# A change to a kernel

A Trainium2 kernel in Tile. Each change is traced through the code before it is run; then its result is given, and at the end why.

## The inputs

From the reference program:

~~~python
D_MODEL = 1024
BATCH = 1
SEQ = 1024
DEPTH = 1
DEC_BATCH = 8
DEC_SEQ = 8
PAST_LEN = 8192
PAGE_SIZE = 128
N_META = 16
D_RNN = D_MODEL
LRU_BLOCKS = 8
LRU_BLOCK = D_RNN // LRU_BLOCKS
CONV_W = 4
LRU_C = 8.0
HG_HEADS = 8
HG_DK = 128
HG_DV = D_MODEL // HG_HEADS
D_HG_K = HG_HEADS * HG_DK
D_HG_V = HG_HEADS * HG_DV
HG_CHUNK = 32
D_FF = 4 * D_MODEL
EPS = 1e-6
COL_WIDTHS = (D_RNN, D_RNN, D_HG_K, D_HG_K, D_HG_V, D_HG_V, D_MODEL, D_MODEL)
D_IN = D_RNN * 2 + D_HG_K * 2 + D_HG_V * 2 + D_MODEL * 2
kernel_name = 'hybrid_rglru_hgrn2_meta_decode_step'
_drawn_inputs = setup_inputs
def setup_inputs(seed: int = 0) -> dict:
    key = jax.random.key(seed)
    ks = jax.random.split(key, 24)
    nrm = jax.random.normal
    f32 = jnp.float32
    u = jax.random.uniform(ks[13], (DEPTH, D_RNN), f32, 0.9, 0.999) ** (1.0 / LRU_C)
    return {
        'x_prompt': nrm(ks[0], (BATCH, SEQ, D_MODEL), f32),
        'x_sample': nrm(ks[1], (DEC_BATCH, DEC_SEQ, D_MODEL), f32),
        'state_conv': nrm(ks[2], (DEPTH, DEC_BATCH, CONV_W - 1, D_RNN), f32),
        'state_rglru': nrm(ks[3], (DEPTH, DEC_BATCH, D_RNN), f32),
        'state_hgrn': 0.5 * nrm(ks[4], (DEPTH, DEC_BATCH, HG_HEADS, HG_DK, HG_DV), f32),
        'meta_tokens': nrm(ks[5], (N_META, D_MODEL), f32),
        'norm_gains': 1.0 + 0.05 * nrm(ks[6], (DEPTH, 4, D_MODEL), f32),
        'w_in': nrm(ks[7], (DEPTH, D_MODEL, D_IN), f32) * D_MODEL ** -0.5,
        'conv_w': nrm(ks[8], (DEPTH, CONV_W, D_RNN), f32) * CONV_W ** -0.5,
        'conv_b': 0.02 * nrm(ks[9], (DEPTH, D_RNN), f32),
        'rg_w': nrm(ks[10], (DEPTH, LRU_BLOCKS, LRU_BLOCK, LRU_BLOCK), f32) * LRU_BLOCK ** -0.5,
        'rg_b': 0.02 * nrm(ks[11], (DEPTH, D_RNN), f32),
        'ig_w': nrm(ks[12], (DEPTH, LRU_BLOCKS, LRU_BLOCK, LRU_BLOCK), f32) * LRU_BLOCK ** -0.5,
        'ig_b': 0.02 * nrm(ks[14], (DEPTH, D_RNN), f32),
        'lru_lambda': jnp.log(u) - jnp.log1p(-u),
        'hgrn_lb': 0.5 * nrm(ks[15], (DEPTH + 1, D_HG_K), f32),
        'hgrn_gnorm': 1.0 + 0.05 * nrm(ks[16], (DEPTH, D_HG_V), f32),
        'w_branch_a': nrm(ks[17], (DEPTH, D_RNN, D_MODEL), f32) * D_RNN ** -0.5,
        'w_branch_b': nrm(ks[18], (DEPTH, D_HG_V, D_MODEL), f32) * D_HG_V ** -0.5,
        'w_out': nrm(ks[19], (DEPTH, D_MODEL, D_MODEL), f32) * D_MODEL ** -0.5,
        'w_up': nrm(ks[20], (DEPTH, D_MODEL, D_FF), f32) * D_MODEL ** -0.5,
        'w_down': nrm(ks[21], (DEPTH, D_FF, D_MODEL), f32) * D_FF ** -0.5,
    }
def setup_inputs(seed=0):
    import zlib
    import numpy as np
    out = dict(_drawn_inputs(seed))
    spreads = {}
    factors = {'rg_b': 8.0, 'ig_b': 8.0}
    for name, (base, spread) in spreads.items():
        noise = np.random.default_rng([zlib.crc32(name.encode()), seed]).standard_normal(out[name].shape)
        drawn = base * np.exp(spread * noise) if base else spread * noise
        out[name] = __import__('jax').numpy.asarray(drawn.astype(out[name].dtype))
    for name, factor in factors.items():
        out[name] = (out[name] * factor).astype(out[name].dtype)
    return out
~~~

## The kernel

This version passes the check below. Parts that the changes do not touch are left out, as marked.

~~~python
import math
from contextlib import ExitStack
import concourse.bass as bass
from concourse import mybir
from concourse._compat import with_exitstack
F32 = mybir.dt.float32
F16 = mybir.dt.float16
U8 = mybir.dt.uint8
AF = mybir.ActivationFunctionType
OP = mybir.AluOpType
PSUM = bass.MemoryType.PSUM
DRAM = bass.MemoryType.DRAM
P = 128
# ... lines 14 to 17 left out
NPR = NM + NP_
NB = 8
LS = 8
T = NPR + NB * LS
TO = T - NM
HT = T // 2
CT = HT // 2
HW = TO // 2
CQ = HW // 2
UW = 3 + NPR + NB * (3 + LS)
CW = UW - 3
# ... lines 29 to 42 left out
(P_CW, P_CB, P_RB, P_IB, P_LAM, P_LB0, P_LB1, P_GN, P_G0, P_G1, P_G2, P_G3) = (
    0, 4, 5, 6, 7, 8, 9, 10, 11, 12, 13, 14)
NPAR = 15
U_, G_, Q_, FG, I_, OG, MA, MB = (8 * i for i in range(8))
PLAIN = [FG, Q_] + [I_ + h for h in range(8)]
HPAIRS = []
for _h in range(0, 7):
    if _h % 2 == 0:
        HPAIRS += [(OG + _h, FG + _h + 1), (Q_ + _h + 1, OG + _h + 1)]
    else:
        HPAIRS += [(FG + _h + 1, Q_ + _h + 1)]
GPAIRS = [(MB + 2 * i, MB + 2 * i + 1) for i in range(4)] + [(MA + 2 * i, MA + 2 * i + 1) for i in range(4)]
UPAIRS = [(U_ + h, G_ + h) for h in range(8)]
LSEQ = ["u0", "u1", "u2", "u3", "u4", "u5", "u6", "u7", "g3", "g4", "g5", "g6", "g7"]
@with_exitstack
def layer_kernel(ctx, tc, xT, w_pl, w_pr, w_o, w_up, w_dn, gw, par, sconv, slru, shg,
                 cident, cmask, crow, yT, o_conv, o_h, o_sp, o_ss):
    nc = tc.nc
    ACT, DVE, POOL, PE = nc.scalar, nc.vector, nc.gpsimd, nc.tensor
    def sbuf(c, name, bufs=1, side="left", fine=True):
# ... lines 63 to 69 stand in the diff
    psd = psum_ctx.enter_context(tc.tile_pool(name="psd", bufs=1, space=PSUM))
    psh = psum_ctx.enter_context(tc.tile_pool(name="psh", bufs=2, space=PSUM))
    dram = ctx.enter_context(tc.tile_pool(name="dram", bufs=1, space=DRAM))
    cnt = [0]
    def nm(s):
        cnt[0] += 1
        return f"{s}_{cnt[0]}"
    def bank(tag="h"):
        return psh.tile([P, 512], F32, tag=tag, name=nm("ph"))
    dtags = ["d0", "d1", "d2", "d3"]
    def dtile(tag):
        return psd.tile([P, 512], F32, tag=tag, name=nm("pd"))
    def dbank():
        dtags.append(dtags.pop(0))
        return dtile(dtags[-1])
    def drain(g):
        for _ in g:
            pass
    def advance(g, n):
# ... lines 89 to 98 stand in the diff
        add_unit("pl", w_pl[npl])
        npl += 1
    def add_pair():
        nonlocal npr
        add_unit("pr", w_pr[npr])
        npr += 1
    for _ in range(4):
        add_plain()
    for h in range(0, 7):
        if h % 2 == 0:
            add_pair()
        add_pair()
        if h:
            add_plain()
    for _ in range(16):
        add_pair()
    for i in range(8):
        add_pair()
        if i >= 4:
            for j in range(2):
                add_unit("wo", w_o[2 * (i - 4) + j])
    for g in range(NG):
        for src in (w_up, w_dn):
            for i in range(4):
                add_unit("pr", src[4 * g + i])
    st = {"raw": 0, "unit": 0}
    rawq = []
    def raw_dma():
        if st["raw"] < len(raws):
            t = wst.tile([P, 2, 512], F32, tag="ws", name=nm("ws"))
            nc.sync.dma_start(t, raws[st["raw"]])
            st["raw"] += 1
            rawq.append(t)
    def raw_get():
# ... lines 133 to 138 stand in the diff
        hi, lo = dst
        if len(src.shape) == 2:
            src = src.rearrange("p (k c) -> p k c", c=P)
# ... lines 142 to 151 stand in the diff
        def gen_plain():
            t0 = raw_get()
            ops[0] = w_split(t0[:, 0], next(slot))
            yield
            ops[1] = w_split(t0[:, 1], next(slot))
            raw_dma()
        def gen_wo():
            t0 = raw_get()
            w_split(t0.rearrange("p b (k c) -> p (b k) c", c=P), next(slot))
# ... lines 161 to 190 stand in the diff
        cur["ops"], cur["gen"] = prep(**kw)
    def take(**kw):
        drain(cur["gen"])
        ops = cur["ops"]
        begin(**kw)
        return ops
    def wadv(n):
        advance(cur["gen"], n)
    class BG:
        def __init__(self):
            self.q = []
            self.wait = 0.0
        def add(self, g):
            self.q.append(g)
        def advance(self):
            try:
                r = next(self.q[0])
                self.wait += 1.0 if r is None else r
            except StopIteration:
                self.q.pop(0)
# ... lines 211 to 216 left out
        def drain(self, left=0):
# ... lines 218 to 226 left out
            PE.matmul(o, h[:, k, :], bl[:, k, c0:c0 + w], start=False, stop=False, skip_group_check=not first)
            PE.matmul(o, l[:, k, :], bh[:, k, c0:c0 + w], start=False, stop=(k == nk - 1),
                      skip_group_check=not first)
    def pair(ops, B, c0, w, s0, s1, tk):
        t4, t3, t1, t2 = dtags
        dtags[:] = [t2, t3, t4, t1]
        U = uvp.tile([P, 2, CT], F32, tag="U", name=nm("U"))
        u, v = U[:, 0, :w], U[:, 1, :w]
        b4 = dtile(t4)[:, :w]
        prod(b4, ops["S1"], B(3), 4, c0, w, True)
        ACT.activation(v, b4, AF.Copy)
        tk(0)
        b3 = dtile(t3)[:, :w]
        prod(b3, ops["S3"], B(5), 4, c0, w, True)
        DVE.tensor_tensor(v, v, b3, op=OP.add)
        tk(1)
        b1 = dtile(t1)[:, :w]
        prod(b1, ops["A11"], B(0), 4, c0, w, True)
        ACT.activation(u, b1, AF.Copy)
# ... lines 246 to 258 stand in the diff
        tk(6)
    def dopair(B, s0, s1, cw, tk):
        ops = take()
        for c in range(2):
            def tk_(i):
                if (c == 0 and i in (1, 2, 4, 6)) or c == 1:
                    wadv(1)
                tk()
            pair(ops, B, c * cw, cw, s0, s1, tk_)
    class Slab:
        def __init__(self, dst, post):
            self.d, self.post = dst, post
# ... lines 271 to 283 stand in the diff
            return t.rearrange("p (e t) -> p e t", e=2)[:, :, c0:c0 + w]
        h = t.shape[-1] // 2
        return t[:, e * h + c0:e * h + c0 + w]
    def whole(t):
        return lambda c0, w: part(t, None, c0, w)
    def etile(e, w, n=CT):
        t = etp.tile([P, 2, CT], F32, tag="et", name=nm("et"))
        return t[:, :, :w] if e is None else t[:, e, :w]
    def slab_f(h, F, ZZ):
        def post(d, s, e, c0, w):
            ACT.activation(d, s, AF.Tanh, scale=0.5 / KAP)
            ACT.activation(part(ZZ[:, 1, :], e, c0, w), d, AF.Identity, scale=nhk[:, h:h + 1], bias=hk[:, h:h + 1])
            ACT.activation(d, d, AF.Identity, scale=hl[:, h:h + 1], bias=hp[:, h:h + 1])
        return Slab(whole(F), post)
    def slab_silu(dst):
        def post(d, s, e, c0, w):
            t1 = etile(e, w)
            ACT.activation(t1, s, AF.Tanh, scale=0.5 / KAP)
            DVE.scalar_tensor_tensor(d, t1, 1.0, s, op0=OP.add, op1=OP.mult)
        return Slab(whole(dst), post)
    def slab_g(gm):
        def post(d, s, e, c0, w):
            t1 = etile(e, w)
            ACT.activation(t1, s, AF.Square, scale=1.0 / KAP)
            DVE.scalar_tensor_tensor(t1, t1, 1.0 / GC, s, op0=OP.add, op1=OP.mult)
            ACT.activation(t1, t1, AF.Tanh, scale=GS * GC / KAP)
            DVE.scalar_tensor_tensor(d, t1, 1.0, s, op0=OP.add, op1=OP.mult)
        return Slab(whole(gm), post)
    class SlabU:
        def __init__(self, up, sv):
            self.up, self.sv = up, sv
        def one(self, e, c0, w, a, b=None):
            t0 = e * HT + c0
            n = min(w, NPR - t0)
# ... lines 318 to 328 stand in the diff
        return Slab(whole(t), post)
    def slab_branch(t, done=None):
        def post(d, s, e, c0, w):
            th = part(t, e, c0, w)
            DVE.scalar_tensor_tensor(th, th, 1.0, s, op0=OP.add, op1=OP.mult)
            if done:
                done(th, e, c0, w)
        return Slab(lambda c0, w: etile(None, w), post)
    def rs_mm(sq, starts, ps):
        for i, s in enumerate(starts):
            PE.matmul(ps[:, i:i + 1], sq[:, s:s + P], ones, start=True, stop=True)
    def rs_pow(ps, n, pool, bias):
        t = pool.tile([P, n], F32, tag="st", name=nm("st"))
        DVE.tensor_scalar(t, ps[:, :n], bias, None, op0=OP.add)
        rs = pool.tile([P, n], F32, tag="rs", name=nm("rs"))
        POOL.tensor_tensor(rs, t, mhalf[:, :n], op=OP.pow)
        return rs
    def rs_bcast(rs, items, ps):
        for i, skip, n, off in items:
            PE.matmul(ps[:, off:off + n], rs[:, i:i + 1].to_broadcast([P, P]), ident[:, skip:skip + n],
                      start=True, stop=True)
    def chunk_tiles(w):
        starts, items = [], []
        o = 0
        while o < w:
            n = min(P, w - o)
            s = o if n == P else w - P
            items.append((len(starts), P - n, n, o))
            starts.append(s)
# ... lines 358 to 360 left out
    etp = sbuf(xnctx, "etp", 2)
    xnp = sbuf(xnctx, "xnp")
# ... lines 363 to 372 left out
    hg = sbuf(hctx1, "hg")
    hz = sbuf(hctx1, "hz", 2, "right")
    xs = {}
    def x_load(n):
# ... lines 377 to 380 left out
        else:
            for tag in {0: ("V", "S0"), 2: ("S", "A"), 3: ("Kt", "sq")}[n]:
                ts.append((hz if tag in ("A", "V") else hg).tile([P, 4, CT], F32, tag=tag, name=nm("xs")))
# ... lines 384 to 394 left out
    def norm_sq(n):
        q = []
        for i in range(2):
            pool, tag = (hg, ("HZh", "HZl")[i]) if n % 2 else (hz, "sg")
            t = pool.tile([P, 4, CT], F32, tag=tag, name=nm("nsq"))
            ACT.activation(t, xs[n][i], AF.Square)
            q.append(t)
        nst[n] = q
    def norm_add0(n):
        q = nst[n]
        (POOL if n else DVE).tensor_tensor(q[0], q[0], q[1], op=OP.add)
# ... lines 406 to 415 left out
    def norm_pow(n):
        nst[n] = rs_pow(nst[n], len(CTILES[0]), hg, D * EPS)
    def norm_bc(n):
        ps = bank()
        rs_bcast(nst[n], CTILES[1], ps)
        nst[n] = ps
    def norm_xn(n):
        c0, c1 = CHN[n], CHN[n] + CT
        def lo(j):
            src = xs[n][j // 2][:, 2 * (j % 2):2 * (j % 2) + 2]
            (POOL if n >= 2 and j % 2 == 0 else DVE).tensor_tensor(xl[:, 2 * j:2 * j + 2, c0:c1], src, xh[:, 2 * j:2 * j + 2, c0:c1], op=OP.subtract)
        for j in range(4):
            for k in (2 * j, 2 * j + 1):
                xk = xs[n][k // 4][:, k % 4]
                DVE.scalar_tensor_tensor(xk, xk, g0[:, k:k + 1], nst[n][:, :CT], op0=OP.mult, op1=OP.mult)
            src = xs[n][j // 2][:, 2 * (j % 2):2 * (j % 2) + 2]
            ACT.activation(xh[:, 2 * j:2 * j + 2, c0:c1], src, AF.Copy)
            if j:
                lo(j - 1)
            yield
        lo(3)
    def x_sums(n):
# ... lines 438 to 446 stand in the diff
        def flush():
# ... lines 448 to 460 stand in the diff
    ident = cst.tile([P, P], F32, name="ident")
    ones = cst.tile([P, 1], F32, name="ones")
    DVE.memset(ones, 1.0)
    warm = cst.tile([P, 1], F32, name="warm")
    x_load(0)
    ACT.activation(warm, ones, AF.Exp)
    raw_dma()
    nc.sync.dma_start(ident, cident)
    nc.sync.dma_start(pt, par)
    x_load(1)
    raw_dma()
    mhalf = cst.tile([P, 9], F32, name="mhalf")
    DVE.memset(mhalf, -0.5)
    sm = cst.tile([P, 16, 8], F32, name="sm")
    g0, hl, hp, hk, nhk, n4sp, p2sp, rbh, ibh, gnp, g1, g2, g3 = (sm[:, i, :] for i in range(13))
    cwk = cst.tile([P, 4, 8], F32, name="cwk")
    tmp8 = cst.tile([P, 12, 8], F32, name="tmp8")
    identk = cst.tile([P, P], F32, name="identk")
    DVE.tensor_scalar(g0, pt[:, P_G0, :], SX * math.sqrt(D), None, op0=OP.mult)
    l0, l1 = pt[:, P_LB0, :], pt[:, P_LB1, :]
    t = [tmp8[:, i, :] for i in range(12)]
    def params1():
        DVE.tensor_tensor(t[0], l0, l1, op=OP.max)
        DVE.tensor_tensor(t[1], l0, t[0], op=OP.subtract)
        DVE.tensor_tensor(t[2], l1, t[0], op=OP.subtract)
        ACT.activation(t[3], t[1], AF.Exp)
        ACT.activation(t[4], t[2], AF.Exp)
        DVE.tensor_tensor(t[5], t[3], t[4], op=OP.add)
        DVE.reciprocal(t[5], t[5])
        DVE.tensor_tensor(t[6], t[3], t[5], op=OP.mult)
        DVE.tensor_scalar(hl, t[6], -0.5, 0.5, op0=OP.mult, op1=OP.add)
        DVE.tensor_scalar(hp, t[6], 0.5, 0.5, op0=OP.mult, op1=OP.add)
        DVE.tensor_scalar(hk, hl, SKR, None, op0=OP.mult)
        DVE.tensor_scalar(nhk, hl, -SKR, None, op0=OP.mult)
        ACT.activation(t[7], lam, AF.Abs)
        ACT.activation(t[8], t[7], AF.Exp, scale=-1.0)
    lam = pt[:, P_LAM, :]
    def params2():
        DVE.tensor_scalar(t[9], t[8], 2.0, None, op0=OP.add)
        DVE.reciprocal(t[9], t[9])
        DVE.tensor_tensor(t[9], t[8], t[9], op=OP.mult)
        DVE.tensor_tensor(t[10], t[9], t[9], op=OP.mult)
# ... lines 503 to 507 left out
        DVE.tensor_tensor(t[11], t[11], t[9], op=OP.mult)
        DVE.tensor_scalar(t[0], lam, -1.0, 0.0, op0=OP.mult, op1=OP.max)
        DVE.scalar_tensor_tensor(t[0], t[11], 2.0, t[0], op0=OP.mult, op1=OP.add)
        DVE.tensor_scalar(n4sp, t[0], -4.0, None, op0=OP.mult)
        DVE.tensor_scalar(p2sp, t[0], 2.0, None, op0=OP.mult)
# ... lines 513 to 518 left out
    lm = hg.tile([P, 8, 64], U8, name="lm")
    rowm = hg.tile([P, 9], F32, name="rowm")
    QM = hg.tile([P, 9, 80], F32, name="QM")
    HZ = []
    def setup_h():
        HZ.extend(hg.tile([P, 2, T], F16, tag=n, name=n) for n in ("HZh", "HZl"))
        HZh, HZl = HZ
        nc.sync.dma_start(rowm, crow)
        DVE.tensor_scalar(identk, ident, 1.0 / SKR, None, op0=OP.mult)
        DVE.tensor_scalar(gnp, pt[:, P_GN, :], math.sqrt(P) / OK2, None, op0=OP.mult)
        POOL.tensor_copy(lm, lmf)
        POOL.memset(HZh[:, 1, :], 0.0)
        POOL.memset(HZl[:, 1, :], 0.0)
# ... lines 532 to 542 left out
    def levels(h):
# ... lines 544 to 546 left out
        A = hz.tile([P, 9, P], F32, tag="A", name=nm("A"))
# ... lines 548 to 552 left out
        def dosplit_lo(L):
            zv, hv, lv = (pairs(t, L, LW[L]) for t in (ZZ, HZh, HZl))
            DVE.tensor_tensor(lv, zv, hv, op=OP.subtract)
# ... lines 556 to 567 left out
        for c0 in (0, 4, 8):
# ... lines 569 to 575 left out
            if c0 < 8:
                DVE.tensor_tensor(A[:, c0:c0 + n, :], ps.rearrange("p (c t) -> p c t", t=P),
                                  identk[:, None, :].to_broadcast([P, n, P]), op=OP.mult)
            else:
                DVE.tensor_tensor(A[:80, 8, :80], ps[:80, :80], identk[:80, :80], op=OP.mult)
# ... lines 581 to 584 left out
        for li, L in enumerate(LV):
# ... lines 586 to 602 left out
            DVE.copy_predicated(bass.AP(tensor=A.tensor, offset=A.offset + L,
                                        ap=[A.ap[0], [P, 8], [2 * L, nb], [1, L]]),
                                mk[:, None].to_broadcast([P, 8, nb, L]),
# ... lines 606 to 613 left out
            nt = hg.tile([P, nbk], F32, tag=f"tot{L}", bufs=2 if L in (4, 8, 64) else 1, name=nm("tot"))
# ... lines 615 to 622 left out
    def tail(h, A, tots):
        ZZ, V, sg = hd["ZZ", h], hd["V", h], hd["sg", h]
        K = ZZ[:, 1, :]
        S0 = hg.tile([P, NB, P], F32, tag="S0", name=nm("S0"))
        nc.sync.dma_start(S0, shg[h])
        Kt = hg.tile([P, 9, P], F32, tag="Kt", name=nm("Kt"))
        for c0 in (0, 4, 8):
# ... lines 630 to 638 left out
        Vm = hg.tile([P, 9, P], F32, tag="sq", name=nm("Vm"))
        DVE.tensor_tensor(Vm[:80], V[:80, 8:9, :].to_broadcast([80, 9, P]),
                          rowm[:80, :, None].to_broadcast([80, 9, P]), op=OP.mult)
        yield
        S = hg.tile([P, 9, P], F32, tag="S", name=nm("S"))
        for c0 in (0, 4):
# ... lines 645 to 657 left out
        POOL.tensor_copy(QM[:, 0, :NM], ZZ[:, 0, 8 * P:NPR])
        qmv = bass.AP(tensor=QM.tensor, offset=QM.offset + 80 + NM, ap=[QM.ap[0], [88, NB], [1, LS]])
        ACT.activation(qmv, ZZ[:, 0, NPR:T].rearrange("p (b s) -> p b s", s=LS), AF.Copy, scale=SKR)
# ... lines 661 to 664 left out
        for g in range(2):
            ps = bank("t")
            PE.matmul(ps, Kt[:80, 8, :], Vm[:80, 1 + 4 * g:5 + 4 * g, :].rearrange("p c v -> p (c v)"), start=True, stop=True)
            psS.append(ps)
        sn = hg.tile([P, NB, P], F32, tag="Kt", name=nm("sn"))
        DVE.tensor_tensor(sn, S0, tots[8][:, 130:138, None].to_broadcast([P, NB, P]), op=OP.mult)
        for g in range(2):
            sv = sn[:, 4 * g:4 * g + 4, :].rearrange("p c v -> p (c v)")
            DVE.tensor_tensor(sv, sv, psS[g], op=OP.add)
        nc.gpsimd.dma_start(o_ss[h], sn)
        yield 2
        o2 = hg.tile([P, 9, P], F32, tag="sq", name=nm("o2"))
        ss = hg.tile([P, 9], F32, tag="ss", name=nm("ss"))
        rs = hg.tile([P, 9], F32, tag="rs", name=nm("rs"))
# ... lines 679 to 687 left out
        for c0 in (0, 4, 8):
# ... lines 689 to 691 left out
            for c in range(c0, c0 + n):
# ... lines 693 to 700 left out
                jk = hg.tile([P, P], F32, tag="jk", name=nm("jk"))
                ACT.activation(jk[:rows], po, AF.Square, accum_out=ss[:rows, c:c + 1])
            st = hg.tile([P, 4], F32, tag="st", name=nm("st"))
            DVE.tensor_scalar(st[:rows, :n], ss[:rows, c0:c0 + n], P * EPS * OK2 * OK2, None, op0=OP.add)
            POOL.tensor_tensor(rs[:rows, c0:c0 + n], st[:rows, :n], mhalf[:rows, :n], op=OP.pow)
# ... lines 706 to 717 left out
    def vgroup(ops, V, c0, n, tk):
        ps = dbank()
        rows = P if c0 < 8 else 80
        for c in range(c0, c0 + n):
            po = ps[:rows, (c - c0) * P:(c - c0 + 1) * P]
            for k in range(KT):
                wh, wl = ops[k // 4]
# ... lines 725 to 731 left out
    def dplain(ws, ss, e, c0, w, hooks={}):
        pss = [dbank()[:, :w], bank("t")[:, :w]]
        t0 = e * HT + c0
        for k in range(KT):
            if k in hooks:
                hooks[k]()
            for ops, ps in zip(ws, pss):
                wh, wl = ops[k // 4]
                PE.matmul(ps, wh[:, k % 4, :], xh[:, k, t0:t0 + w], start=(k == 0), stop=False)
                PE.matmul(ps, wh[:, k % 4, :], xl[:, k, t0:t0 + w], start=False, stop=False)
                PE.matmul(ps, wl[:, k % 4, :], xh[:, k, t0:t0 + w], start=False, stop=(k == KT - 1))
        def evac():
            for s, ps in zip(ss, pss):
                s.one(e, c0, w, ps)
        return evac
    hd = {}
    def new(kind, h):
        pool, shape = {"F": (hg, [P, T]), "Q": (hg, [P, T]), "sg": (hz, [P, T]), "ZZ": (hz, [P, 2, T]),
                       "V": (hz, [P, 9, P])}[kind]
        hd[kind, h] = pool.tile(shape, F32, tag=kind, name=nm(kind))
        return hd[kind, h]
# ... lines 753 to 761 left out
    def vdense(h, more=None):
        ops = take()
        V = new("V", h)
# ... lines 765 to 769 left out
        for c0, n in VG:
            vgroup(ops, V, c0, n, tk)()
    E = mybir.EngineType
    V0G = [[(0, 2)], [(5, 1)], [(2, 3)], [(6, 2), (8, 1)]]
    with tc.manual_schedule(engines={E.PE, E.DVE, E.Pool, E.Activation}):
        POOL.memset(QM, 0.0)
# ... lines 776 to 778 left out
        begin()
        opf = take()
# ... lines 781 to 789 left out
        opq = take()
# ... lines 791 to 800 left out
        for n in range(4):
# ... lines 802 to 805 left out
            if n == 0:
                opv = take()
# ... lines 808 to 851 left out
    def gate(i, t0, t1, tk):
        dopair(BX, slab_gate(t0), slab_gate(t1), CT, tk)
        for m, t_ in enumerate((t0, t1)):
# ... lines 855 to 860 left out
    gate(1, hg.tile([P, T], F32, tag="F", name=nm("th")), hg.tile([P, T], F32, tag="Q", name=nm("th")), tick2)
# ... lines 862 to 867 left out
    gst = sbuf(gctx, "gst", 2)
    lr = sbuf(lctx, "lr", 2)
    upp = sbuf(lctx, "upp", 2, "right")
# ... lines 871 to 878 left out
    def lru(h, up, gm):
# ... lines 880 to 882 left out
        ACT.activation(c1, up[:, 0:CW], AF.Identity, scale=cwk[:, 0, h:h + 1], bias=pt[:, P_CB, h:h + 1])
        yield
        for k in range(1, 4):
            DVE.scalar_tensor_tensor(c1, up[:, k:k + CW], cwk[:, k, h:h + 1], c1, op0=OP.mult, op1=OP.add)
            yield
        ACT.activation(convout[:, h, 0, :], up[:, NPR:NPR + 3], AF.Copy, scale=1.0 / KAP)
        ACT.activation(convout[:, h, 1:, :], up[:, NPR + 3:].rearrange("p (b s) -> p b s", s=11)[:, :, 8:], AF.Copy,
# ... lines 890 to 897 left out
        DVE.scalar_tensor_tensor(gwl, gws, SW, gwh, op0=OP.mult, op1=OP.subtract)
        DVE.scalar_tensor_tensor(ul, c1, SY, uh, op0=OP.mult, op1=OP.subtract)
        yield
        th = []
        for i, bb in ((0, rbh), (1, ibh)):
            tt = lr.tile([P, CW], F32, tag=f"th{i}", name=nm("th"))
            th.append(tt)
            for a0, a1 in CHU:
# ... lines 906 to 910 left out
                ACT.activation(tt[:, a0:a1], ps[:, :w], AF.Tanh, scale=0.5 / (SW * SY), bias=bb[:, h:h + 1])
                yield 0.5
        bgB.add(lru2(h, c1, th, gm))
    def lru2(h, c1, th, gm):
# ... lines 915 to 918 left out
        DVE.scalar_tensor_tensor(c1, th[1], 1.0, c1, op0=OP.add, op1=OP.mult)
# ... lines 920 to 922 left out
        DVE.scalar_tensor_tensor(m, a, 1.0, m, op0=OP.add, op1=OP.mult)
# ... lines 924 to 926 left out
        DVE.tensor_tensor(b, m, c1, op=OP.mult)
# ... lines 928 to 931 left out
        DVE.tensor_tensor(bf, bf, tm, op=OP.add)
# ... lines 933 to 935 left out
        DVE.tensor_tensor_scan(hh, a, b, 0.0, op0=OP.mult, op1=OP.add)
        POOL.tensor_copy(hout[:, h, 0:1], hh[:, NPR - 1:NPR])
        POOL.tensor_copy(hout[:, h, 1:], hh[:, NPR + 10:NPR + 10 + 78:11])
        yield
        y = a
        POOL.tensor_tensor(y[:, :NP_], hh[:, NM:NPR], gm[:, NM:NPR], op=OP.mult)
# ... lines 942 to 944 left out
        POOL.tensor_tensor(ysv, hv_, gsv, op=OP.mult)
# ... lines 946 to 948 left out
        bgB.step(rate)
        bgA.step(rate)
    ybctx = ExitStack()
    def y_prep(s, scale, dh, dl, pool):
        def load(k):
            t = pool.tile([P, 2, TO], F32, tag="ys", name=nm("ys"))
            nc.sync.dma_start(t, y_d[s][k])
            return t
        nxt = load(0)
        for k in range(4):
            t = nxt
            if k < 3:
                nxt = load(k + 1)
            b11, b12, b21, b22 = t[:, 0, :HW], t[:, 0, HW:], t[:, 1, :HW], t[:, 1, HW:]
            def out(src, i, n=1):
                if n == 2:
                    hi, lo = dh(i, k, 2), dl(i, k, 2)
                else:
                    hi, lo = dh(i, k), dl(i, k)
# ... lines 968 to 983 stand in the diff
            out(b21, 6)
            yield
    bgY = BG()
    def ticky():
        bgY.step(1.2)
    for s in LSEQ:
        i = int(s[1])
        if s[0] == "u":
            up = upp.tile([P, UW], F32, tag="up", name=nm("up"))
            POOL.memset(up[:, 0:3], 0.0)
            sv = up[:, NPR + 3:].rearrange("p (b s) -> p b s", s=11)
            POOL.tensor_copy(sv[:, :, 0:3], sconv_t[:, i, :, :])
            gm = upp.tile([P, T], F32, tag="gm", name=nm("gm"))
            bgA.drain(1)
            dopair(BX, SlabU(up, sv), slab_g(gm), CT, tickl)
            bgA.add(lru(i, up, gm))
        else:
            if i == 6:
                bgA.drain()
# ... lines 1003 to 1006 left out
                ybp = sbuf(ybctx, "ybp", 1, "right")
                ysp = sbuf(ybctx, "ysp", 2)
# ... lines 1009 to 1043 left out
    mxp = sbuf(mxctx, "mxp", 1, "right")
    mh = mxp.tile([P, KT, TO], F16, name="mh")
    ml = mxp.tile([P, KT, TO], F16, name="ml")
    woh = mxp.tile([P, 8, KT, P], F16, name="woh")
    wol = mxp.tile([P, 8, KT, P], F16, name="wol")
    wo = [(woh[:, j], wol[:, j]) for j in range(8)]
    acctx = ExitStack()
    acp = sbuf(acctx, "acp", 1, "right")
    def merge(j, ac):
        def f(th, e, c0, w):
            POOL.tensor_tensor(th, th, part(ac, e, c0, w), op=OP.add)
            mhv, mlv = part(mh[:, j], e, c0, w), part(ml[:, j], e, c0, w)
            sc = 0.5 / SW
            ACT.activation(mhv, th, AF.Copy, scale=sc)
            DVE.scalar_tensor_tensor(mlv, th, sc, mhv, op0=OP.mult, op1=OP.subtract)
        return f
    for p in range(4):
        ta = thn
        if p < 3:
            thn = th_load(p + 5)
        ac = acp.tile([P, 2, TO], F32, tag="ac", name=nm("ac"))
        nc.sync.dma_start(ac, ac_d[p])
# ... lines 1066 to 1072 stand in the diff
            yield from last
        cur["gen"] = chainw()
        s0, s1 = (slab_branch(ta[:, m], merge(2 * p + m, ac[:, m])) for m in range(2))
        for c in range(2):
            def tk_(i):
                if i != 6 or c == 1:
                    wadv(1)
            pair(ops, BYa, c * CQ, CQ, s0, s1, tk_)
    acctx.close()
    gctx.close()
    xnctx.close()
    psum_ctx.close()
    pq = ctx.enter_context(tc.tile_pool(name="pq", bufs=8, space=PSUM, reuse_waits="tile"))
    ctx.enter_context(tc.manual_schedule(engines={mybir.EngineType.PE}))
    def qbank():
        return pq.tile([P, 512], F32, tag="q", name=nm("q"))
    ep = sbuf(ctx, "ep")
    hctx = ExitStack()
    hop = sbuf(hctx, "hop")
    hoh = hop.tile([P, 7, 4, HW], F16, name="hoh")
    hol = hop.tile([P, 7, 4, HW], F16, name="hol")
# ... lines 1094 to 1103 stand in the diff
        ACT.activation(bh, src, AF.Copy)
        DVE.tensor_tensor(bl, src, bh, op=OP.subtract)
    class Steps:
        def __init__(self):
            self.q = []
        def add(self, g, wait, key=None):
            self.q.append([g, wait, key])
        def step(self, dt):
            for e in list(self.q):
                e[1] -= dt
                while e[1] <= 0:
                    try:
                        e[1] += next(e[0])
                    except StopIteration:
                        self.q.remove(e)
                        break
        def drain(self, key=None):
            for e in list(self.q):
                if key is None or e[2] == key:
                    drain(e[0])
# ... lines 1124 to 1126 left out
    n3 = sbuf(ctx3, "n3", 2)
    KO = SY * SW
    WM = 144
    def stats(acc, w, bias, pool, out):
# ... lines 1131 to 1137 left out
        out.append(ps[:, :w])
    WIN = [(0, 144), (144, 128), (272, 144), (416, 128)]
    x2c = {}
    def norm2(c0, w, half, xx, acc):
        r = w / CQ + 0.1
        t0 = half * HW + c0
# ... lines 1144 to 1146 left out
        for j in range(0, KT, 2):
            xr = n3.tile([P, 2, WM], F32, tag="xr", name=nm("xr"))
            nc.scalar.dma_start(xr[:, :, :w], xT[:, j:j + 2, NM + t0:NM + t0 + w])
            DVE.tensor_tensor(xx[:, j:j + 2, :w], xx[:, j:j + 2, :w], out[0][:, None].to_broadcast([P, 2, w]), op=OP.mult)
            POOL.tensor_tensor(xx[:, j:j + 2, :w], xx[:, j:j + 2, :w], xr[:, :, :w], op=OP.add)
# ... lines 1152 to 1156 left out
        nc.sync.dma_start(x2_d[:, :, t0:t0 + w], xx[:, :, :w])
# ... lines 1158 to 1167 left out
        for k in range(4):
            hh, hl_ = hoh[:, :, k, c0:c0 + w], hol[:, :, k, c0:c0 + w]
            tt = ebuf(k % 2).rearrange("p (s w) -> p s w", s=4)[:, :, :w]
            bsums([tt[:, i] for i in range(4)], xx[:, k, :w], hn[:, k, :w], hn[:, k + 4, :w], xx[:, k + 4, :w], DVE if k == 3 and c0 == 272 else POOL)
            bsplit(hn[:, k:8:4, :w], hh[:, 0:2], hl_[:, 0:2])
            bsplit(xx[:, k + 4, :w], hh[:, 2], hl_[:, 2])
            bsplit(tt, hh[:, 3:7], hl_[:, 3:7])
            yield 0.1
    last = {}
    t1 = [opp] * 4
    def behind(g, n=99):
        for _ in range(n):
            with tc.issue_after(last["a"].ins), tc.issue_after(last["v"].ins):
                if next(g, 0) == 0:
# ... lines 1182 to 1186 left out
    for n, (c0, w) in enumerate(WIN):
        bgN.drain(n - 2)
        for half in range(2):
            t0 = half * HW + c0
            xx = n3.tile([P, KT, WM], F32, tag=f"x2{half}", name=nm("x2c"))
            acc = n3.tile([P, 2, WM], F32, tag="acc", name=nm("acc"))
            for j in range(KT):
                ps = qbank()
                for k in range(KT):
                    PE.matmul(ps[:, :w], wo[j][0][:, k, :], mh[:, k, t0:t0 + w], start=(k == 0), stop=False)
                    PE.matmul(ps[:, :w], wo[j][0][:, k, :], ml[:, k, t0:t0 + w], start=False, stop=False)
                    PE.matmul(ps[:, :w], wo[j][1][:, k, :], mh[:, k, t0:t0 + w], start=False, stop=(k == KT - 1))
                last["a"] = ACT.activation(xx[:, j, :w], ps[:, :w], AF.Copy, scale=g1[:, j:j + 1])
                if j % 2 == 0:
                    sq = acc if j == 0 else n3.tile([P, 2, WM], F32, tag="s", name=nm("s"))
                ACT.activation(sq[:, j % 2, :w], ps[:, :w], AF.Square)
                if j % 2 and j > 1:
                    last["v"] = DVE.tensor_tensor(acc[:, :, :w], acc[:, :, :w], sq[:, :, :w], op=OP.add)
                bgN.step(24 * (w / 2400 + 0.0025))
# ... lines 1206 to 1212 stand in the diff
    KD = SA * SW
    mlp = {}
    def pairc(ops, B, c0, w, fin, hook=None):
        b4, b3, b1, b2 = qbank(), qbank(), qbank(), qbank()
        U = uvp.tile([P, 2, CT], F32, tag="U", name=nm("U"))
        u, v = U[:, 0, :w], U[:, 1, :w]
        def p(b, name, bi, first):
            prod(b[:, :w], ops[name], B(bi), 4, c0, w, first)
            if hook:
                hook(12 * (w / 2400 + 0.0025))
        p(b4, "S1", 3, True)
        ACT.activation(v, b4[:, :w], AF.Copy)
        p(b3, "S3", 5, True)
        DVE.tensor_tensor(v, v, b3[:, :w], op=OP.add)
# ... lines 1227 to 1233 stand in the diff
        fin(b1[:, :w], b3[:, :w], b4[:, :w], u, v, c0, w)
    eb = [0]
    def up_fin(i, eng=DVE):
        def fin(b1, b3, b4, u, v, c0, w):
# ... lines 1238 to 1247 stand in the diff
            hh, hl_ = aoh[:, :, i, c0:c0 + w], aol[:, :, i, c0:c0 + w]
            t = [ebuf(i)[:, :544].rearrange("p (s w) -> p s w", s=2)[:, :, :w] for i in range(2)]
            bsums([t[i // 2][:, i % 2] for i in range(4)], e[:, 0], e[:, 1], e[:, 2], e[:, 3], eng)
            bsplit(e[:, 1:4], hh[:, 0:3], hl_[:, 0:3])
            bsplit(t[0], hh[:, 3:5], hl_[:, 3:5])
            bsplit(t[1], hh[:, 5:7], hl_[:, 5:7])
        return fin
    def dn_fin(g, o):
# ... lines 1256 to 1271 stand in the diff
    mxctx.close()
    mp = sbuf(ctx, "mp", 1, "right")
    aoh = mp.tile([P, 7, 4, HW], F16, name="aoh")
    aol = mp.tile([P, 7, 4, HW], F16, name="aol")
    def BA(i):
        return aoh[:, i], aol[:, i]
    t1ctx = ExitStack()
# ... lines 1279 to 1285 stand in the diff
        for q in range(2):
            pairc(ops01[q], BH, c0, w, up_fin(q, POOL), bgN.step)
    t1ctx.close()
    ctx3.close()
    fp = sbuf(ctx, "fp", 1, "right")
    facc = fp.tile([P, 2, KT, HW], F32, name="facc")
    mlp["facc"] = facc
    npair = 8 * NG - 3
    for q in range(2, npair - 1):
        g, i = divmod(q, 8)
        ops = take()
        for c in range(2):
            if i < 4:
                pairc(ops, BH, c * CQ, CQ, up_fin(i))
            else:
                pairc(ops, BA, c * CQ, CQ, dn_fin(g, i - 4))
            if c == 0:
                wadv(4)
            else:
                drain(cur["gen"])
    hctx.close()
    l1 = sbuf(ctx, "l1", 21)
    l2 = sbuf(ctx, "l2", 2)
    lslot = (single(l1) for _ in range(21))
    lops = [take(slot=lslot)]
    for o in range(1, 4):
        if o < 3:
            lops.append(take(slot=lslot))
        else:
            drain(cur["gen"])
            lops.append(cur["ops"])
    def norm_out(c0, w, sacc):
# ... lines 1318 to 1340 left out
        for i, (half, j) in enumerate(todo):
            t0 = half * HW + c0
            f = facc[:, half, j:j + n, c0:c0 + w]
            DVE.tensor_tensor(f, f, pss[half][:, None, :w].to_broadcast([P, n, w]), op=OP.mult)
            (POOL if i % 2 == 0 else DVE).tensor_tensor(f, f, xrs[i], op=OP.add)
            nc.sync.dma_start(yT[:, j:j + n, t0:t0 + w], f)
            load(i + 4)
            yield 1.5
    for c0, w in LCH:
        sacc = l2.tile([P, 2, 2, CQ], F32, tag="sacc", bufs=1, name=nm("sacc"))
        for o in range(4):
            pairc(lops[o], BA, c0, w, dn_fin(NG - 1, o), bgN.step)
            for half in (1, 0):
                src = facc[:, half, 2 * o:2 * o + 2, c0:c0 + w]
                acc = sacc[:, half, :, :w]
                if o == 0:
                    ACT.activation(acc, src, AF.Square)
                else:
                    s = l2.tile([P, 2, CQ], F32, tag="s", name=nm("s"))
                    ACT.activation(s[:, :, :w], src, AF.Square)
                    (POOL if c0 == 0 and o < 3 else DVE).tensor_tensor(acc, acc, s[:, :, :w], op=OP.add)
                    if o == 3:
                        DVE.tensor_tensor(acc[:, 0], acc[:, 0], acc[:, 1], op=OP.add)
                for r in range(2):
                    ACT.activation(src[:, r], src[:, r], AF.Copy, scale=g3[:, 2 * o + r:2 * o + r + 1])
# ... lines 1366 to 1368 left out
def kernel(**inputs):
# ... lines 1370 to 1407 left out
    for li in range(7):
        L = 2 ** li
        tt = (jj // L) * 2 * L + L + jj % L
        cmask[:, li, :] = (s // (2 * L) == tt // (2 * L)) & (s % (2 * L) < L)
# ... lines 1412 to 1426 left out
    for k, a in arrays.items():
        args[k] = nc.dram_tensor("in_" + k, a.shape, _mybir.dt.from_np(a.dtype), kind="ExternalInput").ap()
    for k, shp in outs.items():
        args[k] = nc.dram_tensor("out_" + k, shp, F32, kind="ExternalOutput").ap()
# ... lines 1431 to 1442 left out
~~~

## The check

Each version is built for the chip and then run in the instruction-level simulator with its race detector on. The run must end, and the outputs must be finite and agree with the reference within bounds. A version can fail by a data race, a semaphore race, a deadlock, NaN or inf, wrong values, a read of memory that it has not written, or a refusal by the build. The simulator fills memory that was never written with NaN and refuses most reads of bytes that still belong to an earlier tile. Tile gives a tile its slot at its first write; tiles of one tag take their slots in the order in which the code first writes them, while other ready work may be reordered; a deadlock over slots is found when the kernel is built.

## Change 1, to the kernel above

~~~diff
--- before.py
+++ after.py
@@ -63,7 +63,7 @@
         return c.enter_context(tc.tile_pool(name=name, bufs=bufs, side=side, reuse_waits="tile" if fine else "pool"))
     cst = sbuf(ctx, "cst")
     wst = sbuf(ctx, "wst", 2)
-    asp = sbuf(ctx, "asp")
+    asp = sbuf(ctx, "asp", 2)
     opp = sbuf(ctx, "opp", 11, "right")
     uvp = sbuf(ctx, "uvp", 2, "right")
     psum_ctx = ExitStack()
@@ -89,10 +89,12 @@
         for _ in range(n):
             if next(g, 0) == 0:
                 return
-    units, raws = [], []
+    units, raws, prs = [], [], []
     def add_unit(kind, src):
         units.append(kind)
-        raws.extend([src] if kind != "pr" else [src[:, 0:2], src[:, 2:4]])
+        raws.append(src if kind != "pr" else src[:, 1:3])
+        if kind == "pr":
+            prs.append(src)
     npl = npr = 0
     def add_plain():
         nonlocal npl
@@ -133,6 +135,16 @@
         if not rawq:
             raw_dma()
         return rawq.pop(0)
+    sums = []
+    nsum = [0]
+    def sum_load():
+        if nsum[0] < len(prs):
+            src = prs[nsum[0]]
+            nsum[0] += 1
+            q = asp.tile([P, 2, 512], F32, tag="sa", name=nm("sa"))
+            nc.sync.dma_start(q, src[:, 0:1].to_broadcast([P, 2, 512]))
+            nc.gpsimd.dma_start(q, src[:, 1:3], accum_op=OP.add)
+            sums.append((q, src))
     def single(pool):
         return (pool.tile([P, 4, P], F16, tag="sh", name=nm("sh")), pool.tile([P, 4, P], F16, tag="sl", name=nm("sl")))
     def w_split(src, dst):
@@ -142,10 +154,9 @@
         ACT.activation(hi, src, AF.Copy, scale=SW)
         DVE.scalar_tensor_tensor(lo, src, SW, hi, op0=OP.mult, op1=OP.subtract)
         return hi, lo
-    def prep(slot=None, eng=None):
+    def prep(slot=None):
         kind = units[st["unit"]]
         st["unit"] += 1
-        eng = eng or POOL
         if slot is None:
             slot = iter(lambda: single(opp), 0)
         ops = {}
@@ -161,30 +172,28 @@
             raw_dma()
             yield
         def gen_pair():
+            if not sums:
+                sum_load()
+            q, src = sums.pop(0)
             t0 = raw_get()
-            a21, a22 = t0[:, 0], t0[:, 1]
-            sa = asp.tile([P, 512], F32, tag="sa", name=nm("sa"))
-            eng.tensor_tensor(sa, a21, a22, op=OP.add)
-            ops["S1"] = w_split(sa, next(slot))
-            yield
-            t1 = raw_get()
-            a11, a12 = t1[:, 0], t1[:, 1]
-            eng.tensor_tensor(a21, a11, a21, op=OP.subtract)
-            ops["S3"] = w_split(a21, next(slot))
-            yield
-            ops["A22"] = w_split(a22, next(slot))
+            sum_load()
+            ops["S1"] = w_split(q[:, 0], next(slot))
+            nc.gpsimd.dma_start(q[:, 0], src[:, 2], accum_op=OP.add)
+            yield
+            ops["S3"] = w_split(q[:, 1], next(slot))
+            yield
+            ops["A22"] = w_split(t0[:, 0], next(slot))
+            nc.sync.dma_start(t0[:, 0], src[:, 3])
+            yield
+            ops["A11"] = w_split(t0[:, 1], next(slot))
+            yield
+            ops["S2"] = w_split(q[:, 0], next(slot))
+            nc.gpsimd.dma_start(q[:, 0], src[:, 3], accum_op=OP.add)
+            yield
+            ops["A12"] = w_split(t0[:, 0], next(slot))
             raw_dma()
             yield
-            ops["A11"] = w_split(a11, next(slot))
-            yield
-            eng.tensor_tensor(sa, sa, a11, op=OP.subtract)
-            ops["S2"] = w_split(sa, next(slot))
-            yield
-            eng.tensor_tensor(sa, a12, sa, op=OP.subtract)
-            ops["S4"] = w_split(sa, next(slot))
-            yield
-            ops["A12"] = w_split(a12, next(slot))
-            raw_dma()
+            ops["S4"] = w_split(q[:, 0], next(slot))
         return ops, {"pl": gen_plain, "wo": gen_wo, "pr": gen_pair}[kind]()
     cur = {}
     def begin(**kw):
@@ -246,13 +255,13 @@
         tk(2)
         b2 = dtile(t2)[:, :w]
         prod(b2, ops["S2"], B(4), 4, c0, w, True)
-        DVE.tensor_tensor(u, u, b2, op=OP.add)
+        DVE.tensor_tensor(u, b2, u, op=OP.subtract)
         tk(3)
         prod(b3, ops["A22"], B(6), 4, c0, w, False)
         s1.both(c0, w, (u, b3), (u, v))
         tk(4)
         prod(b4, ops["S4"], B(2), 4, c0, w, False)
-        s0.one(1, c0, w, u, b4)
+        s0.one(1, c0, w, b4, u)
         tk(5)
         prod(b1, ops["A12"], B(1), 4, c0, w, False)
         s0.one(0, c0, w, b1)
@@ -271,13 +280,13 @@
         def one(self, e, c0, w, a, b=None):
             d = self.d(c0, w)[:, e]
             if b is not None:
-                DVE.tensor_tensor(d, a, b, op=OP.add)
+                DVE.tensor_tensor(d, a, b, op=OP.subtract)
                 a = d
             self.post(d, a, e, c0, w)
         def both(self, c0, w, x0, x1):
             d = self.d(c0, w)
-            DVE.tensor_tensor(d[:, 0], *x0, op=OP.add)
-            DVE.tensor_tensor(d[:, 1], *x1, op=OP.add)
+            DVE.tensor_tensor(d[:, 0], *x0, op=OP.subtract)
+            DVE.tensor_tensor(d[:, 1], *x1, op=OP.subtract)
             self.post(d, d, None, c0, w)
     def part(t, e, c0, w):
         if e is None:
@@ -318,11 +327,11 @@
             if b is None:
                 ACT.activation(self.up[:, 3 + t0:3 + t0 + n], a[:, :n], AF.Copy)
             else:
-                DVE.tensor_tensor(self.up[:, 3 + t0:3 + t0 + n], a[:, :n], b[:, :n], op=OP.add)
+                DVE.tensor_tensor(self.up[:, 3 + t0:3 + t0 + n], a[:, :n], b[:, :n], op=OP.subtract)
                 if n < w:
                     def s(x):
                         return x[:, n:].rearrange("p (b s) -> p b s", s=LS)
-                    DVE.tensor_tensor(self.sv[:, :, 3:3 + LS], s(a), s(b), op=OP.add)
+                    DVE.tensor_tensor(self.sv[:, :, 3:3 + LS], s(a), s(b), op=OP.subtract)
     def slab_gate(t):
         def post(d, s, e, c0, w):
             ACT.activation(d, s, AF.Tanh, scale=0.5 / KAP)
@@ -438,9 +447,9 @@
         (b11, b21), (b12, b22) = xs[2 * n], xs[2 * n + 1]
         c0 = n * CT
         late = []
-        def out(i, t, a, b):
+        def out(i, t, a, b, op=OP.subtract):
             hi, lo = tsh[:, i, :, c0:c0 + CT], tsl[:, i, :, c0:c0 + CT]
-            (POOL if (n, i) in ((0, 2), (0, 3), (1, 2), (1, 3)) else DVE).tensor_tensor(t, a, b, op=OP.subtract)
+            (POOL if (n, i) in ((0, 2), (0, 3), (1, 2), (1, 3)) else DVE).tensor_tensor(t, a, b, op=op)
             ACT.activation(hi, t, AF.Copy)
             flush()
             late.append((lo, t, hi))
@@ -448,13 +457,13 @@
             if late:
                 lo, t, hi = late.pop()
                 DVE.tensor_tensor(lo, t, hi, op=OP.subtract)
-        out(0, b11, b12, b11)
+        out(0, b11, b11, b12)
         yield
         out(2, b12, b22, b12)
         yield
-        out(1, b22, b22, b11)
-        yield
-        out(3, b21, b21, b22)
+        out(1, b22, b22, b11, OP.add)
+        yield
+        out(3, b21, b22, b21)
         yield
         flush()
     pt = cst.tile([P, NPAR, 8], F32, name="par")
@@ -968,16 +977,16 @@
                 ACT.activation(hi, src, AF.Copy, scale=scale)
                 DVE.scalar_tensor_tensor(lo, src, scale, hi, op0=OP.mult, op1=OP.subtract)
             out(t[:, :, :HW], 0, 2)
-            POOL.tensor_tensor(b11, b12, b11, op=OP.subtract)
+            POOL.tensor_tensor(b11, b11, b12, op=OP.subtract)
             yield
             out(b22, 2)
             POOL.tensor_tensor(b12, b22, b12, op=OP.subtract)
             yield
             out(b11, 3)
-            POOL.tensor_tensor(b22, b22, b11, op=OP.subtract)
+            POOL.tensor_tensor(b22, b22, b11, op=OP.add)
             yield
             out(b12, 5)
-            POOL.tensor_tensor(b21, b21, b22, op=OP.subtract)
+            POOL.tensor_tensor(b21, b22, b21, op=OP.subtract)
             yield
             out(b22, 4)
             yield
@@ -1066,7 +1075,7 @@
         drain(cur["gen"])
         ops = cur["ops"]
         gens = [prep(slot=iter([wo[2 * p + j]]))[1] for j in range(2)]
-        begin(eng=POOL)
+        begin()
         def chainw(gens=gens, last=cur["gen"]):
             for g in gens:
                 yield from g
@@ -1094,10 +1103,10 @@
     def BH(i):
         return hoh[:, i], hol[:, i]
     def bsums(tt, b12, b11, b21, b22, eng):
-        eng.tensor_tensor(tt[0], b12, b11, op=OP.subtract)
-        eng.tensor_tensor(tt[1], b22, tt[0], op=OP.subtract)
+        eng.tensor_tensor(tt[0], b11, b12, op=OP.subtract)
+        eng.tensor_tensor(tt[1], b22, tt[0], op=OP.add)
         eng.tensor_tensor(tt[2], b22, b12, op=OP.subtract)
-        eng.tensor_tensor(tt[3], b21, tt[1], op=OP.subtract)
+        eng.tensor_tensor(tt[3], tt[1], b21, op=OP.subtract)
     def ebuf(i):
         return ep.tile([P, 576], F32, tag=f"ET{i}", name=nm("ET"))
     def bsplit(src, bh, bl):
@@ -1206,7 +1215,7 @@
             DVE.tensor_tensor(acc[:, 0, :w], acc[:, 0, :w], acc[:, 1, :w], op=OP.add)
             bgN.add(norm2(c0, w, half, xx, acc), 3.0, n)
             if n == 0 and half == 0:
-                ops01 = [take(slot=(single(p) for p in t1), eng=DVE)]
+                ops01 = [take(slot=(single(p) for p in t1))]
                 gens1 = cur["gen"]
                 bgN.add(slow(behind(gens1, 3), 2.5), 4.0, "w1")
     KU = SX * SW
@@ -1227,7 +1236,7 @@
         p(b1, "A11", 0, True)
         ACT.activation(u, b1[:, :w], AF.Copy)
         p(b2, "S2", 4, True)
-        DVE.tensor_tensor(u, u, b2[:, :w], op=OP.add)
+        DVE.tensor_tensor(u, b2[:, :w], u, op=OP.subtract)
         p(b3, "A22", 6, False)
         p(b4, "S4", 2, False)
         p(b1, "A12", 1, False)
@@ -1238,10 +1247,10 @@
             eb[0] ^= 1
             e = ep.tile([P, 4, CQ], F32, tag=f"EB{eb[0]}", name=nm("EB"))[:, :, :w]
             sc = math.sqrt(SA) / KU
-            DVE.tensor_tensor(e[:, 3], u, v, op=OP.add)
-            DVE.tensor_tensor(e[:, 2], u, b3, op=OP.add)
+            DVE.tensor_tensor(e[:, 3], u, v, op=OP.subtract)
+            DVE.tensor_tensor(e[:, 2], u, b3, op=OP.subtract)
             ACT.activation(e[:, 2:4], e[:, 2:4], AF.Relu, scale=sc)
-            DVE.tensor_tensor(e[:, 0], u, b4, op=OP.add)
+            DVE.tensor_tensor(e[:, 0], b4, u, op=OP.subtract)
             ACT.activation(e[:, 1], b1, AF.Relu, scale=sc)
             ACT.activation(e[:, 0], e[:, 0], AF.Relu, scale=sc)
             ACT.activation(e, e, AF.Square)
@@ -1256,16 +1265,16 @@
         def fin(b1, b3, b4, u, v, c0, w):
             f11, f21, f12, f22 = (mlp["facc"][:, q // 2, 2 * o + q % 2, c0:c0 + w] for q in range(4))
             if g == 0:
-                DVE.tensor_tensor(f22, u, v, op=OP.add)
-                DVE.tensor_tensor(f21, u, b3, op=OP.add)
-                DVE.tensor_tensor(f12, u, b4, op=OP.add)
+                DVE.tensor_tensor(f22, u, v, op=OP.subtract)
+                DVE.tensor_tensor(f21, u, b3, op=OP.subtract)
+                DVE.tensor_tensor(f12, b4, u, op=OP.subtract)
                 ACT.activation(f11, b1, AF.Copy)
             else:
                 DVE.tensor_tensor(f22, f22, u, op=OP.add)
                 DVE.tensor_tensor(f21, f21, u, op=OP.add)
-                DVE.tensor_tensor(f12, f12, u, op=OP.add)
-                DVE.tensor_tensor(f22, f22, v, op=OP.add)
-                DVE.tensor_tensor(f21, f21, b3, op=OP.add)
+                DVE.tensor_tensor(f12, f12, u, op=OP.subtract)
+                DVE.tensor_tensor(f22, f22, v, op=OP.subtract)
+                DVE.tensor_tensor(f21, f21, b3, op=OP.subtract)
                 DVE.tensor_tensor(f12, f12, b4, op=OP.add)
                 DVE.tensor_tensor(f11, f11, b1, op=OP.add)
         return fin
@@ -1279,7 +1288,7 @@
     t1p = sbuf(t1ctx, "t1p", 3, "right")
     bgN.drain("w1")
     t1 += [t1p] * 3
-    ops01.append(take(eng=POOL))
+    ops01.append(take())
     for n, (c0, w) in enumerate(LCH):
         if n:
             bgN.drain(n + 1)
~~~

### Trace

1. Hunks in order.
   - `asp` goes to 2 buffers. Tag `"sa"` goes from `[P, 512]` to `[P, 2, 512]` F32.
   - `raws` now holds one `src[:, 1:3]` per pair unit, and `prs` keeps `src`.
   - `sum_load` is new: a broadcast DMA, then an accumulating DMA into `q`.
   - `prep`, the `begin` call in the merge loop and the two `ops01` calls lose `eng`.
   - `gen_pair` builds sums by DMA and refills `t0[:, 0]`. S4 and A12 swap places.
   - `pair`, `Slab`, `SlabU`, `pairc`, `up_fin` and `dn_fin` change signs.
   - `x_sums`, `y_prep` and `bsums` change signs of the B sums.

2. Weight blocks. The old code has `a21, a22 = t0[:, 0], t0[:, 1]` from `src[:, 0:2]` and `a11, a12` from `src[:, 2:4]`, so src is (a21, a22, a11, a12). The new `q` is (a21, a21) plus (a22, a11), giving S1 = a21+a22 and S3 = a21+a11. Adding `src[:, 2]` gives S2 = a11+a21+a22, and adding `src[:, 3]` gives S4 = the sum of all four. `t0` holds a22 and a11, then a12 in half 0. Each name matches its contents.

3. B operands. `y_prep` gives B3 = b11-b12, B5 = b22-b12, B4 = b22+b11-b12 and B6 = B4-b21. `bsums` gives the same four. `x_sums` gives them through `out(0, b11, b11, b12)`, `out(2, b12, b22, b12)`, `out(1, ..., OP.add)` and `out(3, b21, b22, b21)`. `flush` writes `lo` from `t` before a later `out` overwrites `t`: i=0 writes b11, i=2 b12, i=1 b22, i=3 b21, all distinct.

4. Do the signs still yield the product? u = S2·B4 - a11·b11 = a11(b22-b12) + (a21+a22)(b11-b12+b22).
   - f22 = u - S1·B3 - S3·B5: the a11 terms cancel, leaving a21·b12 + a22·b22.
   - f21 = u - S3·B5 - a22·B6 = a21·b11 + a22·b21.
   - f12 = S1·B3 + S4·b22 - u = a11·b12 + a12·b22.
   - f11 is unchanged.

   The value suspicion is closed by `s0.one(1, c0, w, b4, u)` with subtract, and by the matching order `DVE.tensor_tensor(e[:, 0], b4, u, op=OP.subtract)`.

5. `dn_fin` with g > 0: f22 += u, -= v; f21 += u, -= b3; f12 -= u, += b4. These are the same three forms. `SlabU.one` subtracts in both the prompt part and the `s(a), s(b)` part. The printed call `s.one(e, c0, w, ps)` passes no `b` and is unaffected. Each changed DVE op has at most one PSUM input.

6. Is an accumulating DMA legal and ordered? The Trainium skill's page on DMA bandwidth and descriptors ties accumulate to the GpSimd queue, forbids reliance on queue order, and requires a wait on the earlier DMA's semaphore. The lines use `nc.gpsimd.dma_start(..., accum_op=OP.add)` with F32 on both sides. The destination names each element once; only the source of the broadcast repeats. `q` is one tile, so the sync write, accumulate, ACT and DVE reads, and next accumulate are tracked overlapping accesses, and waits are generated for them. No race shows.

7. Refill of `t0[:, 0]`. The A22 split reads it on ACT and DVE, then sync writes a12, then the A12 split reads it, all through the same tile. `t0[:, 1]` is read by A11 before the trailing `raw_dma()`. Every pair now gets one raw tile and issues one, so two wst slots suffice on the first, middle and last trips. At the end `raw_dma` stops at `len(raws)`.

8. Slots of `"sa"`. Unit 0: `sums` is empty, q0 is loaded and popped, and q1 is loaded. Unit 1 pops q1 and loads q2 into q0's slot. q0's last reader is the S4 split of unit 0, which `drain(cur["gen"])` emits before unit 1's generator starts. `chainw` also runs its generators in sequence. At the last unit `nsum[0] < len(prs)` is false. No cycle over these slots appears.

9. Slots of `"sh"`/`"sl"`. There are still seven singles and six yields per pair: S1, S3, A22, A11, S2, A12, S4. The first four fit beside the seven held of 11; the other three follow PE releases in the second half at the same positions as before. `behind(gens1, 3)` still takes three. `lslot` still gives 3 × 7 = 21.

10. Space. `"sa"` goes from 2048 × 1 = 2048 bytes to 4096 × 2 = 8192, so 6144 more, and `asp` lives in `ctx` to the end. The fullest printed moment is after `fp` opens, before `hctx.close()`. `WIN` ends at 416 + 128 = 544, so HW = 544 and CQ = 272; CT = 276. KT is 8 because norm2 indexes `xx[:, k + 4]` for k in 0..3. Bytes per partition:
    - hop: `hoh`, `hol`, each 7·4·544·2 = 30464, together 60928.
    - mp: `aoh`, `aol`, 60928. Sum 121856.
    - fp: 2·8·544·4 = 34816. Sum 156672.
    - wst: 2 × 4096 = 8192. Sum 164864.
    - opp: 11 × (1024 + 1024) = 22528. Sum 187392.
    - uvp: 2 × 2208 = 4416. Sum 191808.
    - ep: `ET0`, `ET1` at 2304 and `EB0`, `EB1` at 4352, together 13312. Sum 205120.
    - asp: before 2048, sum 207168; after 8192, sum 213312.

11. Limit. The Trainium skill's SBUF page gives about 208 KiB usable per partition on trn2: 224 KiB less 16 KiB of descriptor scratch, or 212992 bytes. The new sum is 320 over before `cst`. The printed `cst` tiles add ident 512, identk 512, sm 512, par 480, tmp8 384, cwk 128, mhalf 36, ones 4 and warm 4, about 2572 before padding. The total becomes about 215900, roughly 2.9 KB too much. The kernel before comes to about 209740, which fits with about 3.2 KB spare, consistent with its passing.

12. Could one of those pools be gone by then? `asp`, `wst`, `opp`, `uvp`, `ep`, `mp` and `fp` are all entered on `ctx`. `hop` is on `hctx`, closed only after the loop whose `pairc(ops, BH, ...)` reads `hoh`. `xnctx`, `gctx`, `mxctx`, `ctx3` and `t1ctx` are closed and were not counted. Left and right sides share one partition range, so splitting them gives no room. Any reduced scratch reserve would be in unprinted code.

13. Weighing. Algebra, DMA ordering, raw rotation and slot counts all hold. The one fault found is 6 KiB more in a pool that is live at a peak with about 3 KB free. It would be met at build, on every schedule, when `fp` is placed. The forecast is a refusal for lack of SBUF space; the remaining doubt is the exact usable size.

Verdict before the run: the build refuses it (chance of passing: 20 in 100).

### Result

The version was refused by the build.

~~~text
ValueError: Not enough space for pool "ysp" with 17 kb per partition, max_allocated=0 in MemoryType.SB. There was 12.875 kb per partition left
  Pool allocated at kernel.py:63
  line 1441, in kernel: layer_kernel(tc, **args)
~~~

## Trying a fix

The message concerns `ysp`: two `[P, 2, TO]` F32 tiles, 2 x 8704 = 17408 bytes or 17 kb, against 12.875 kb left, so 4.125 kb is missing. Step 10 found the cause, though at a later peak: `asp` grew by 6 kb, from 2 kb to 8. Without that growth 18.875 kb would be left, so `asp` may grow by only 1.875 kb. One `[P, 2, 512]` buffer, 2 kb more, still misses by 128 bytes. The repair holds the sums in the old 2 kb. Half 1 of `q` is needed only for S3 = a11 + a21, and `t0[:, 1]` already holds a11, which is dead after its split; a21 can be accumulated there by DMA. Then one `[P, 512]` tile carries S1, S2 and S4. With one buffer, the next `sum_load` is put after the S4 split, the last reader of this unit's `q`.

~~~diff
--- before.py
+++ after.py
@@ -64,5 +64,5 @@
     cst = sbuf(ctx, "cst")
     wst = sbuf(ctx, "wst", 2)
-    asp = sbuf(ctx, "asp", 2)
+    asp = sbuf(ctx, "asp")
     opp = sbuf(ctx, "opp", 11, "right")
     uvp = sbuf(ctx, "uvp", 2, "right")
@@ -142,7 +142,7 @@
             src = prs[nsum[0]]
             nsum[0] += 1
-            q = asp.tile([P, 2, 512], F32, tag="sa", name=nm("sa"))
-            nc.sync.dma_start(q, src[:, 0:1].to_broadcast([P, 2, 512]))
-            nc.gpsimd.dma_start(q, src[:, 1:3], accum_op=OP.add)
+            q = asp.tile([P, 512], F32, tag="sa", name=nm("sa"))
+            nc.sync.dma_start(q, src[:, 0])
+            nc.gpsimd.dma_start(q, src[:, 1], accum_op=OP.add)
             sums.append((q, src))
     def single(pool):
@@ -177,22 +177,23 @@
             q, src = sums.pop(0)
             t0 = raw_get()
-            sum_load()
-            ops["S1"] = w_split(q[:, 0], next(slot))
-            nc.gpsimd.dma_start(q[:, 0], src[:, 2], accum_op=OP.add)
-            yield
-            ops["S3"] = w_split(q[:, 1], next(slot))
+            ops["S1"] = w_split(q, next(slot))
+            nc.gpsimd.dma_start(q, src[:, 2], accum_op=OP.add)
+            yield
+            ops["A11"] = w_split(t0[:, 1], next(slot))
+            nc.gpsimd.dma_start(t0[:, 1], src[:, 0], accum_op=OP.add)
             yield
             ops["A22"] = w_split(t0[:, 0], next(slot))
             nc.sync.dma_start(t0[:, 0], src[:, 3])
             yield
-            ops["A11"] = w_split(t0[:, 1], next(slot))
-            yield
-            ops["S2"] = w_split(q[:, 0], next(slot))
-            nc.gpsimd.dma_start(q[:, 0], src[:, 3], accum_op=OP.add)
+            ops["S3"] = w_split(t0[:, 1], next(slot))
+            yield
+            ops["S2"] = w_split(q, next(slot))
+            nc.gpsimd.dma_start(q, src[:, 3], accum_op=OP.add)
             yield
             ops["A12"] = w_split(t0[:, 0], next(slot))
             raw_dma()
             yield
-            ops["S4"] = w_split(q[:, 0], next(slot))
+            ops["S4"] = w_split(q, next(slot))
+            sum_load()
         return ops, {"pl": gen_plain, "wo": gen_wo, "pr": gen_pair}[kind]()
     cur = {}
~~~

`asp` is back to 2048 bytes, so every space total equals that of the passing kernel, `ysp` and the later peaks included. The seven singles and six yields remain, and the first four singles are the same set. S3 now waits for an accumulate into `t0[:, 1]`, before `t0` is released. Each new wait points backwards in program order. The remaining risk is a fault in accumulating DMAs or signs that the refused build hid. Chance of passing: 82 in 100.

The patched version passed the check.

The patched version passed, so the build now finds room for `ysp` and for every later pool, and sums built by DMA give right values in this order; it was not run on a chip. The patch cures the fault. It gives up the second `"sa"` buffer and the early load: the next unit's sums are now loaded only after the S4 split. Moving `sum_load()` was not tested alone.

## Why change 1 failed

The deciding rule comes from the message: a pool must fit in what is left per partition when it is placed, and a pool still open counts in full. Before the change `asp` held one `[P, 512]` tile, because the sums were made in place on chip in `sa` and in the raw tile's own halves. That small tile left `ysp` its room.

On a chip. The build refuses this version, so no program exists and nothing reaches a chip.

The trace in hindsight. The forecast was right. Steps 10 to 13 decided it: 6144 more bytes in `asp`, live to the end. The byte sums in steps 10 and 11 recount correctly, 213312 and about 215900, though `cst` rests on printed tiles only.

Step 10, "The fullest printed moment is after `fp` opens": `ysp` is tighter. Without the growth it leaves 1920 bytes, against about 3252 by the step's own figures at `fp`.

Step 13, "when `fp` is placed": the build stopped earlier, at `ysp`. The `fp` refusal, about 2.9 KB over, was not run.

The refusal left the algebra, DMA ordering and slot steps untested. The patched version bears out the signs of steps 3 to 5, which it leaves as they were, and the use of accumulating DMAs. It does not test the slots of step 8, since it has one `"sa"` buffer and a later `sum_load()`.

To carry over. When a change enlarges a pool, add the growth at its own opening and at each later pool opening while it is still open, not only at the one that looks fullest. Here two buffers of a doubled tile cost 6 KiB where under 2 KiB was spare.
